# A change to a kernel

A Trainium2 kernel in raw Bass. Each change is traced through the code before it is run; then its result is given, and at the end why.

## The inputs

From the reference program:

~~~python
D_MODEL = 1024
BATCH = 1
SEQ = 512
DEPTH = 1
GDN_HEADS = 4
GDN_HEAD_DIM = 128
GDN_WIDTH = GDN_HEADS * GDN_HEAD_DIM
CONV_WIDTH = 4
CHUNK = 64
SWA_HEADS = 8
SWA_HEAD_DIM = 64
SWA_WIDTH = SWA_HEADS * SWA_HEAD_DIM
DILATED_PATTERNS = ((128, 1), (512, 4), (2048, 16))
NUM_BUCKETS = 32
MAX_DISTANCE = 2048
MIX_WIDTH = GDN_WIDTH + SWA_WIDTH
IN_SIZES = (GDN_WIDTH, GDN_WIDTH, GDN_WIDTH, GDN_WIDTH, GDN_HEADS, GDN_HEADS,
            SWA_WIDTH, SWA_WIDTH, SWA_WIDTH)
IN_COLS = sum(IN_SIZES)
D_FF = ((-(-8 * D_MODEL // 3)) + 255) // 256 * 256
RMS_EPS = 1e-6
DEPTH_2 = 2
GRID_W = 64
CTX_LEN = 256
HEAD_DIM = 64
Q_BLOCK = 128
ROPE_THETA = 10000.0
EPS = 1e-6
MIX_HALF = D_MODEL // 2
NA_HEADS = MIX_HALF // HEAD_DIM
NA_WIN_R = 8
NA_WIN_C = 16
DA_VDIM = 2 * HEAD_DIM
DA_HEADS = MIX_HALF // DA_VDIM
GQA_Q_HEADS = MIX_HALF // HEAD_DIM
GQA_KV_HEADS = GQA_Q_HEADS // 4
HY_WIDTH = MIX_HALF
HY_EMB_DIM = 33
HY_FILTER_ORDER = 64
HY_FAST_DECAY = 0.3
def setup_inputs(seed=0):
    out = dict(first_inputs(seed))
    for name, value in second_inputs(seed + 1).items():
        if name != "x":
            out[name + "_2"] = value
    return out
def setup_inputs(seed=0):
    import zlib
    import numpy as np
    out = dict(_drawn_inputs(seed))
    spreads = {}
    factors = {'ffn_conv_b_2': 7.279,
     'na_q_gain_2': 8.0,
     'na_k_gain_2': 8.0,
     'na_rpb_2': 64.0,
     'da_q_gain_2': 8.0,
     'da_k_gain_2': 8.0,
     'da_lambda_q1_2': 6.789,
     'da_lambda_k1_2': 5.757,
     'da_lambda_q2_2': 8.0,
     'da_lambda_k2_2': 8.0,
     'da_subln_gain_2': 4.798,
     'gqa_q_gain_2': 8.0,
     'gqa_k_gain_2': 8.0,
     'hy_conv_b_2': 4.462,
     'hy_b2_2': 2.732,
     'hy_freq_2': 8.0}
    for name, (base, spread) in spreads.items():
        noise = np.random.default_rng([zlib.crc32(name.encode()), seed]).standard_normal(out[name].shape)
        drawn = base * np.exp(spread * noise) if base else spread * noise
        out[name] = jnp.asarray(drawn.astype(out[name].dtype))
    for name, factor in factors.items():
        out[name] = (out[name] * factor).astype(out[name].dtype)
    return out
~~~

## The kernel

This version passes the check below. Parts that the changes do not touch are left out, as marked.

~~~python
import concourse.bass as bass
import numpy as np
from concourse import mybir
from concourse.alu_op_type import AluOpType as ALU
from contextlib import ExitStack
F32 = mybir.dt.float32
R32 = mybir.dt.float32r
ACT = mybir.ActivationFunctionType
AX = mybir.AxisListType
P = 128
D = 1024
DT = D // P
S = 512
CTX = 256
T = S + CTX
# ... lines 16 to 26 left out
EMB, ORDER = 33, 64
# ... lines 28 to 36 left out
SLOTS = 4
SPLITS = 2
CHUNKS = ((0, 6), (6, 8), (14, 8))
FFN_UNITS = 2 * FT + DT * len(CHUNKS)
LINE = 640
# ... lines 42 to 65 left out
STAGES = [
    "start", "norm1", "dil_project", "dil_attend", "gdn_project", "gdn_masks",
    "gdn_products", "gdn_invert", "gdn_apply", "gdn_scan", "gdn_out", "mix1_split", "mix1_out", "mix1_post", "norm2",
# ... lines 69 to 76 stand in the diff
    ("w_diff_qk", 8), ("w_diff_v", 4), ("w_na_qk", 8), ("w_na_v", 4), ("w_out_e", 8), ("w_ffn2", FFN_UNITS),
    ("w_gqa_qk", 5), ("w_gqa_v", 1), ("w_hy", 12), ("w_out_o", 8), ("w_ffn3", FFN_UNITS),
]
FIRST = {}
UNITS = 0
for _name, _n in STREAM:
    FIRST[_name] = UNITS
# ... lines 84 to 87 left out
        self.eng, self.own, self.n, self.at, self.per = eng, own, 0, None, 0
    def enter(self, at, per):
        self.at, self.per, self.begin = at, per, self.n
# ... lines 91 to 93 left out
        self.at = None
def link(e, ins):
    e.n += 1
    ins.then_inc(e.own, 1)
    e.eng.wait_ge(e.own, e.n if e.at is None else e.at * e.per + (e.n - e.per))
class Core:
    def __init__(self, nc, ctx, dram):
        self.nc, self.ctx, self.dram = nc, ctx, dram
        self.at = nc.sbuf_base + (-nc.sbuf_base) % 32
        self.x = self.place("x_res", DT * T).rearrange("p (t n) -> p t n", t=DT)
        h_at = self.at
        self.h_hi = self.place("act_hi", DT * T, R32).rearrange("p (t n) -> p t n", t=DT)
        self.h_flat = self.over(h_at, "act_place", DT * T)
        mix_at = self.at
        self.mix_flat = self.place("mix", DT * T)
# ... lines 109 to 111 left out
        self.big = self.place("big", 16384)
        self.lo1 = self.over(big_at + 4 * 12288, "act_lo_first", DT * S, R32).rearrange("p (t n) -> p t n", t=DT)
        self.lo2 = self.over(big_at + 4 * 9216, "act_lo_mixer", DT * T, R32).rearrange("p (t n) -> p t n", t=DT)
# ... lines 115 to 117 left out
        self.ring = self.place("ring", SLOTS * D).rearrange("p (s n) -> p s n", s=SLOTS)
        self.w_hi = self.place("w_hi", SPLITS * D, R32).rearrange("p (s n) -> p s n", s=SPLITS)
        self.w_lo = self.place("w_lo", SPLITS * D, R32).rearrange("p (s n) -> p s n", s=SPLITS)
# ... lines 121 to 127 stand in the diff
        levels_at = max(self.at, ada_at + 4 * (5 * D - CCOL["levels"][1]))
        self.at = levels_at + (-levels_at) % 32
        self.ada = self.over(ada_at, "ada_place", 5 * D).rearrange("p (s n) -> p s n", s=5)
        self.pair_probs = [self.probs.rearrange("p s n -> p (s n)"), self.over(ada_at, "pair_probs", 2 * T)]
        self.pair_turned = self.over(ada_at + 4 * 2 * T, "pair_turned", 4 * T)
        self.consts = self.place("consts", NCONST)
        self.mod_flat = self.place("mod", 2 * 96)
        self.mod = self.mod_flat.rearrange("p (l n s) -> p l n s", l=2, s=2)
        self.small = self.place("small", 128)
        self.ps = ctx.enter_context(nc.psum_tensor("ps", [P, 8 * 512], F32))
        self.sems = {}
        self.slot_landed = [self.sem(f"slot_landed_{i}") for i in range(SLOTS)]
        self.unit_done = self.sem("unit_done")
# ... lines 141 to 151 left out
    def over(self, at, name, cols, dtype=F32):
        return self.nc.alloc_sbuf_tensor_at(name, [P, cols], dtype, offset=at)[:, :]
# ... lines 154 to 157 left out
    def sem(self, name):
        if name not in self.sems:
            self.sems[name] = self.ctx.enter_context(self.nc.semaphore(name))
        return self.sems[name]
    def bank(self, b, n=512, off=0):
        return self.ps[:, b * 512 + off:b * 512 + off + n]
    def view(self, buf, off, *shape):
        n = int(np.prod(shape))
        ap = buf[:, off:off + n]
        if len(shape) == 2:
            ap = ap.rearrange("p (a b) -> p a b", a=shape[0])
        if len(shape) == 3:
            ap = ap.rearrange("p (a b c) -> p a b c", a=shape[0], b=shape[1])
        return ap
    def par(self, name, i=0, n=1):
        return self.params[:, COL[name][0] + i:COL[name][0] + i + n]
    def const(self, name, i=0, n=None):
        return self.consts[:, CCOL[name][0] + i:CCOL[name][0] + i + (n or P)]
    def after(self, eng, stage):
        eng.wait_ge(self.vector_stages, STAGES.index(stage) + 1)
        eng.wait_ge(self.scalar_stages, STAGES.index(stage) + 1)
    def slot_ready(self, eng, u, loop=None):
        more = 0 if loop is None else loop[0] * (16 * loop[1] // SLOTS)
        eng.wait_ge(self.slot_landed[u % SLOTS], more + 16 * (u // SLOTS + 1))
def stage_end(k, eng, sem, stage):
    eng.sem_inc(sem, 1)
# ... lines 184 to 196 left out
def unit_products(k, pe, buf, slot, hi, lo, blocks, widths, ready=None):
    for b in range(blocks):
# ... lines 199 to 201 left out
        col = 0
# ... lines 203 to 207 left out
def dense_tensor(k, pe, name, tiles, hi, lo, widths, evac, ready=None, nbuf=4, behind=None):
    v0 = FIRST[name]
    for j in range(tiles):
        if j >= nbuf:
            pe.wait_ge(evac, j - nbuf + 1)
        pe.wait_ge(k.lo_done, v0 + j + 1)
        unit_products(k, pe, j % nbuf, (v0 + j) % SPLITS, hi, lo, DT, widths, ready if j == 0 else None)
        if behind is not None:
            behind(j)
# ... lines 217 to 241 left out
def norm_square(k, s, name, t, src, n, sq=None):
# ... lines 243 to 251 left out
def norm_gather(k, v, name, t, n, sq=None):
    sq = k.sq if sq is None else sq
# ... lines 254 to 256 left out
def norm_root(k, s, name, n):
    s.eng.wait_ge(k.sem("norm_summed"), summed_before(name) + (1 if name in GATHERED else DT))
    if name in GATHERED:
        ins = s.eng.activation(k.small[:, 96:96 + n // P], k.bank(6, n // P), ACT.Sqrt, bias=k.eps)
    else:
        ins = s.eng.activation(k.rstd[:, 0:n], k.ps[:, 6 * 512:6 * 512 + n], ACT.Sqrt, bias=k.eps)
    ins.then_inc(k.sem("norm_rooted"), 1)
def norm_sum(k, pe, name, t, n, sq=None):
    sq = k.sq if sq is None else sq
# ... lines 266 to 268 left out
    last = pe.matmul(k.bank(6), k.const("ones_d"), sq[:, t % 2, 0:S], start=t == 0, stop=t == DT - 1)
    if n > S:
        last = pe.matmul(k.bank(7, n - S), k.const("ones_d"), sq[:, t % 2, S:n], start=t == 0, stop=t == DT - 1)
    last.then_inc(k.sem("norm_summed"), 1)
def norm_gathered_sum(k, pe, name, n, sq=None):
    sq = k.sq if sq is None else sq
# ... lines 275 to 278 left out
        last = pe.matmul(k.bank(6, 1, b), sq[:, 0, b * P:(b + 1) * P], k.const("ones_d")[:, 0:1], start=True, stop=True)
# ... lines 280 to 282 left out
        last = pe.matmul(k.ps[:, 2048 + b * P:2048 + (b + 1) * P], k.small[:, 104 + b:105 + b].broadcast_to([P, P]),
                         k.const("ident"), start=True, stop=True)
# ... lines 285 to 306 left out
def modulate_vector(k, v, name, lo, n):
    rstd = norm_rstd(k, v, name, n)
# ... lines 309 to 320 left out
def modulate_scalar(k, s, name, layer, shift0, n):
    norm_root(k, s, name, n)
    c0, bufs = DT * LOWERED.index(name), (k.sq[:, 0, 0:n], k.sq[:, 1, 0:n], k.probs[:, 0, 0:n])
    for t in range(DT):
        s.eng.wait_ge(k.sem("norm_scaled"), c0 + t + 1)
        for q, (a, b) in enumerate(((0, S), (S, n))):
            if b > a:
                ins = s.eng.activation(bufs[t % 3][:, a:b], bufs[t % 3][:, a:b], ACT.Identity,
# ... lines 329 to 333 left out
        self.k, self.name, self.tiles, self.values, self.units = k, name, tiles, values, units
# ... lines 335 to 440 left out
                    link(v, v.eng.tensor_tensor(k.probs_t[:, 0:S], k.bank(bank), k.const("sin", 0, S), ALU.mult))
                    link(v, v.eng.tensor_tensor(x[:, 0:S], x[:, 0:S], k.const("cos", 0, S), ALU.mult))
# ... lines 443 to 448 left out
    def __init__(self, k, pairs, third, before=None):
# ... lines 450 to 474 left out
        self.last = dict(pairs=self.nth(N), parted=self.first["parted"] + self.wide[N], mixed=self.first["mixed"] + joined,
                         scaled=self.first["scaled"] + 2 * N - joined, chunks=count["chunks"], act=count["act"], dve=count["dve"])
# ... lines 477 to 485 left out
        at = 2 * T * (p % 2)
        return self.k.pair_turned[:, at + a * P:at + b * P]
    def small(self, p, first, h):
        at = first + 2 * (p % 2) + h
# ... lines 490 to 554 left out
        def copy(p, first, end):
            for by, use, a, b, turned, _ in self.chunks[p][first:end]:
                if by == "act":
                    s.eng.wait_ge(self.turned, turned)
                    s.eng.copy(self.probs_turned(p, a, b), k.bank(self.turn_bank(use), (b - a) * P)).then_inc(self.copied[by], 1)
# ... lines 560 to 635 left out
    rstd = norm_rstd(k, v, name, S)
# ... lines 637 to 666 left out
    rstd = norm_rstd(k, v, name, S)
# ... lines 668 to 691 left out
        self.u0, self.ada, self.norm = FIRST[name], ada, norm
# ... lines 693 to 704 left out
        k, at = self.k, ADA * self.ada + n
# ... lines 706 to 720 left out
        k, at = self.k, ADA * self.ada + n
# ... lines 722 to 768 left out
def ffn_scalar(f, s):
    k, n = f.k, f.n
    for c, (m0, nm) in enumerate(CHUNKS):
# ... lines 772 to 776 left out
        def up(it, static):
            for a in range(2):
                m = it * 2 + (m0 + a)
                g = 2048 * a
                tmp = k.probs[:, a, 0:n]
# ... lines 782 to 809 left out
def ffn_vector(f, v):
    k, n = f.k, f.n
    for c, (m0, nm) in enumerate(CHUNKS):
        u = f.u0 + f.off(c)
        def up(it):
            for a in range(2):
                m = it * 2 + (m0 + a)
                g, val = 2048 * a, 2048 * a + 1024
                tmp = k.probs[:, a, :]
                if f.layer is not None:
                    v.eng.wait_ge(f.lin, m + 1)
                    for q, (lo, hi) in enumerate(f.parts):
# ... lines 822 to 824 left out
                        ins = v.eng.scalar_tensor_tensor(tmp[:, lo:hi - 1], k.ps[:, g + lo + 1:g + hi],
# ... lines 826 to 850 left out
        for j in range(DT):
            buf = 1024 * (j % 3)
            v.eng.wait_ge(k.unit_done, u + 2 * nm + j + 1)
            if f.layer is None:
                if c == 0:
                    ins = v.eng.tensor_copy(f.total[:, j, :], k.bank(2 * (j % 3)))
                else:
                    ins = v.eng.tensor_tensor(f.total[:, j, :], k.bank(2 * (j % 3)), f.total[:, j, :], ALU.add)
            else:
                for q, (a, b) in enumerate(f.parts):
                    ins = v.eng.scalar_tensor_tensor(k.x[:, j, a:b], k.ps[:, buf + a:buf + b],
# ... lines 862 to 968 left out
def gqa_project(k):
    q, key, val = gqa_views(k)
    return Projection(k, "w_gqa_qk", 5, "w_gqa_v", 1, P, val, 28, 8, turned=0, jobs=
                      [(q[:, t, 0:S], k.const("heads64"), k.par("gqa_q"), "eps_query", float(HD), True) for t in range(4)]
                      + [(key[:, 0, :], k.const("heads64"), k.par("gqa_k"), "eps", 1.0, True)])
# ... lines 974 to 995 stand in the diff
    return k.small[:, col:col + 16].rearrange("p (b h) -> p h b", h=GH)
def chunk_mat(k, n, blocks):
# ... lines 998 to 1015 left out
def start_scalar(k, s):
    s.eng.wait_ge(k.loaded, 32)
    s.eng.wait_ge(k.sem("lam_sums"), 1)
    s.eng.activation(k.small[:, 114:116], k.bank(7, 2), ACT.Exp).then_inc(k.sem("lam_exps"), 1)
    s.eng.wait_ge(k.sem("lam_exps"), 1)
def values_vector(k, v, name, units, dst, width, blocks):
    v.eng.wait_ge(k.unit_done, FIRST[name] + units)
    for b in range(blocks):
        link(v, v.eng.tensor_copy(dst[:, b, :], k.bank(b, width)))
def dil_project_tensor(k, pe):
    dense_tensor(k, pe, "w_dil_qk", 8, k.h_hi, k.lo1, (S,), k.sem("dil_project_evac"), (k.sem("norm_lo"), 0))
# ... lines 1027 to 1031 left out
        last = pe.matmul(k.ps[0:8, b * 512:b * 512 + n], k.consts[0:1, CCOL["ones"][0]:CCOL["ones"][0] + 8],
                         logs[:, off:off + n], start=False, stop=True)
# ... lines 1034 to 1042 left out
def dil_project_scalar(k, s):
    q, key, _, _ = dil_views(k)
    evac = k.sem("dil_project_evac")
    for j in range(8):
        s.eng.wait_ge(k.unit_done, FIRST["w_dil_qk"] + j + 1)
        split_ahead(k, s, FIRST["w_dil_qk"] + j + 1 + SPLITS)
        src = k.bank(2 * (j % 4))
# ... lines 1050 to 1058 left out
def gdn_project_tensor(k, pe):
# ... lines 1060 to 1063 left out
        last = products(pe, k.ps[0:GATES, 512:2 * 512], (k.w_hi[:, slot, w], k.w_lo[:, slot, w]),
                        (k.h_hi[:, b, 0:S], k.lo1[:, b, 0:S]), b == 0, b == DT - 1)
    last.then_inc(k.unit_done, 1)
    def behind(j):
# ... lines 1068 to 1075 left out
def gdn_project_scalar(k, s):
# ... lines 1077 to 1092 left out
    for j in range(16):
# ... lines 1094 to 1096 left out
        src = k.bank(2 * (j % 4))
# ... lines 1098 to 1107 left out
def gdn_project_vector(k, v):
    x = gdn_views(k)["qkvg"]
    v.eng.wait_ge(k.unit_done, FIRST["w_gdn_gates"] + 1)
    for j in range(12):
        gdn_gates_vector(k, v, j)
        v.eng.wait_ge(k.sem("gdn_lin"), j + 1)
        for back in (1, 2, 3):
            ins = v.eng.scalar_tensor_tensor(x[:, j, back:S], k.bank(2 * (j % 4), S - back), k.par("conv_w", 4 * j + 3 - back),
# ... lines 1116 to 1136 left out
        link(s, s.eng.activation(soft, soft, ACT.Exp, scale=-1.0))
        s.eng.activation(soft, soft, ACT.Ln, bias=k.par("one")[DECAYS]).then_inc(k.sem("gates_exp"), 1)
# ... lines 1139 to 1169 left out
        for row, at, bank in ((y, DECAYS, 1), (beta, slice(0, GH), 3)):
# ... lines 1171 to 1181 left out
        for bank, tile, left in ((0, 8 + h, "masks_v_left"), (1, 4 + h, "masks_k_left")):
# ... lines 1183 to 1207 left out
        link(v, v.eng.tensor_tensor(m["at"][:, blk, :], m["at"][:, blk, :], chunk_mat(k, UPTO, 4), ALU.mult))
# ... lines 1209 to 1227 left out
        for dst, src in ((m["a"][:, blk, :], small_bank(k, base)), (m["at"][:, blk, :], small_bank(k, base + 1)),
                         (m["egc"][:, h, :], k.bank(base + 2))):
# ... lines 1230 to 1373 left out
def gdn_scan_vector(k, v):
    m = gdn_views(k)
    for n in range(S // CHUNK):
        r = slice(CHUNK * (n % 2), CHUNK * (n % 2) + CHUNK)
        for h in range(GH):
            v.eng.wait_ge(k.sem("scan_read"), GH * n + h + 1)
            v.eng.tensor_tensor(m["v_new"][r, h, :], m["u"][r, 4 * h + n // 2, :], k.ps[r, (4 + h) * 512:(4 + h) * 512 + P],
                                ALU.subtract).then_inc(k.sem("scan_new"), 1)
        for h in range(GH):
            v.eng.wait_ge(k.sem("scan_added"), GH * n + h + 1)
            v.eng.scalar_tensor_tensor(m["state"][:, h, :], m["state"][:, h, :],
                                       m["egc"][:, h, CHUNK * n + CHUNK - 1:CHUNK * (n + 1)], k.bank(4 + h, P, P),
                                       ALU.mult, ALU.add).then_inc(k.sem("scan_state"), 1)
    v.eng.wait_ge(k.sem("scan_state"), GH * (S // CHUNK))
def gdn_out_scalar(k, s):
    s.eng.wait_ge(k.sem("scan_made"), 1)
    for h in range(GH):
        if h >= 2:
            s.eng.wait_ge(k.sem("gdn_out_sums"), h - 1)
        s.eng.activation(k.sq[:, h % 2, 0:S], k.bank(h), ACT.Square).then_inc(k.sem("gdn_out_squares"), 1)
    s.eng.wait_ge(k.sem("gdn_out_sums"), GH)
    s.eng.activation(k.small[:, 16:32], k.bank(4, 16), ACT.Sqrt, bias=k.eps).then_inc(k.sem("gdn_out_roots"), 1)
# ... lines 1396 to 1411 left out
def gdn_out_vector(k, v):
# ... lines 1413 to 1416 left out
    v.eng.reciprocal(k.small[:, 32:48], k.small[:, 16:32]).then_inc(k.sem("gdn_out_inverted"), 1)
# ... lines 1418 to 1423 left out
def mix1_out_vector(k, v):
    m = k.view(k.big, 0, DT, S)
    for j in range(DT):
        v.eng.wait_ge(k.unit_done, FIRST["w_out1"] + j + 1)
        v.eng.tensor_copy(m[:, j, :], k.bank(2 * (j % 3))).then_inc(k.sem("mix1_evac"), 1)
        v.eng.wait_ge(k.sem("mix1_evac"), j + 1)
        if j >= 2:
            norm_gather(k, v, "mix1_post", j - 1, S)
    norm_gather(k, v, "mix1_post", DT - 1, S)
# ... lines 1433 to 1468 stand in the diff
def hy_net_vector(k, v, n):
    r = slice(0, ORDER)
    arg, turns = k.probs[r, 1, 0:S], k.sq[r, 0, 0:S]
    v.eng.wait_ge(k.sem("hy_layer"), n + 1)
    link(v, v.eng.tensor_scalar(arg, k.ps[r, 512:512 + S], k.par("hy_b", n)[r], k.par("hy_freq")[r], ALU.add, ALU.mult))
    link(v, v.eng.tensor_scalar(turns, arg, 1.0 / (2.0 * np.pi), ROUND, ALU.mult, ALU.add))
    link(v, v.eng.tensor_scalar(turns, turns, ROUND, None, ALU.subtract))
# ... lines 1476 to 1585 stand in the diff
    d = k.dram
    for half, landed in enumerate(k.x_loaded):
        tiles = slice(half * DT // 2, (half + 1) * DT // 2)
        sp.dma_start(k.x[:, tiles, 0:S], d["x"][:, tiles, :]).then_inc(landed, 16)
    sp.dma_start(k.params[:, :], d["params"]).then_inc(k.loaded, 16)
    early, late = CCOL["levels"][1], CCOL["na_mask"][0]
    sp.dma_start(k.consts[:, early:late], d["consts"][:, early:late]).then_inc(k.loaded, 16)
    for name, n in STREAM:
        u0 = FIRST[name]
        def load(a, it=0):
# ... lines 1596 to 1602 stand in the diff
                    load(a, it)
        for a in range(looped * SLOTS, n):
            if name == "w_out_e" and a == SLOTS + SPLITS:
                k.after(sp, "na_project")
                for t in (1, 2, 3):
                    load_na_bias(k, sp, t)
# ... lines 1609 to 1614 stand in the diff
                    .then_inc(k.sem("dil_bias"), 16)
            load(a)
            if u0 + a == SLOTS - 1:
                for dst, src in ((k.consts[:, 0:early], d["consts"][:, 0:early]),
                                 (k.consts[:, late:NCONST], d["consts"][:, late:NCONST]), (k.x[:, :, S:T], d["ctx"])):
                    sp.dma_start(dst, src).then_inc(k.loaded_late, 16)
    k.after(sp, "ffn3")
    sp.dma_start(d["out"], k.x[:, :, 0:S]).then_inc(k.sem("out_written"), 16)
    sp.wait_ge(k.sem("out_written"), 16)
def gpsimd_program(k, pool):
    def lower(a, it=0):
        pool.wait_ge(k.hi_done, it * SLOTS + (a + 1))
        pool.tensor_tensor(k.w_lo[:, a % SPLITS, :], k.ring[:, a % SLOTS, :], k.w_hi[:, a % SPLITS, :].bitcast(F32),
                           ALU.subtract).then_inc(k.lo_done, 1)
# ... lines 1629 to 1637 left out
    done = 0
    for stage, values, units in (("dil", "w_dil_v", 4), ("diff", "w_diff_v", 4), ("na", "w_na_v", 4),
                                 ("gqa", "w_gqa_v", 1)):
        lower_units(done, FIRST[values] + units + SPLITS)
        done = FIRST[values] + units + SPLITS
        k.pairs[stage].gpsimd(pool)
    lower_units(done, UNITS)
def load_distance_tables(k, act):
    hot, d = k.sem("dil_tables"), k.dram
    act.dma_start(k.big[0:BUCKETS, 10240:10240 + LINE], d["buckets"]).then_inc(hot, 16)
    act.dma_start(k.big[0:BUCKETS, 10880:10888], d["rel_bias"]).then_inc(hot, 16)
    act.dma_start(k.big[0:1, 10888:10888 + LINE], d["log_counts"]).then_inc(hot, 16)
def load_na_bias(k, sp, t):
    wide = 2 * GRID_W - 1
    for h in (2 * t, 2 * t + 1):
        for a in range(2):
# ... lines 1654 to 1668 stand in the diff
    norm_gathered_sum(k, pe, "norm1", S)
    dil_project_tensor(k, pe)
    k.after(pe, "dil_project")
# ... lines 1672 to 1689 left out
    dense_tensor(k, pe, "w_out1", DT, k.h_hi, k.mix_lo, (S,), k.sem("mix1_evac"), mix_lower("mix1"), nbuf=3)
# ... lines 1691 to 1703 left out
    dense_tensor(k, pe, "w_out_e", DT, k.h_hi, k.mix_lo, (S, CTX), k.sem("mix_e_evac"), mix_lower("mix_e"), nbuf=3)
    norm_gathered_sum(k, pe, "mod_f0", T)
    ffn_tensor(Ffn(k, "w_ffn2", 0, T, 1, "mod_a1"), pe, norm_lo("mod_f0"))
    gqa_project(k).tensor(pe, k.lo2, norm_lo("mod_a1"))
# ... lines 1708 to 1721 stand in the diff
    norm_gathered_sum(k, pe, "mod_f1", S)
    ffn_tensor(Ffn(k, "w_ffn3", 1, S, None, None), pe, norm_lo("mod_f1"))
def scalar_program(k, act):
    s = Serial(act, k.sem("scalar_own"))
    end = lambda stage: stage_end(k, act, k.scalar_stages, stage)
# ... lines 1727 to 1786 left out
    ffn_scalar(Ffn(k, "w_ffn2", 0, T, 1, "mod_a1"), s)
    end("ffn2")
    modulate_scalar(k, s, "mod_a1", 1, 0, T)
# ... lines 1790 to 1808 stand in the diff
    along_scalar(k, s, "w_out_o", k.sem("mix_o_evac"), "mod_f1", k.x, S)
    end("mix_o_out")
# ... lines 1811 to 1814 left out
def vector_program(k, dve):
    v = Serial(dve, k.sem("vector_own"))
    end = lambda stage: stage_end(k, dve, k.vector_stages, stage)
# ... lines 1818 to 1820 left out
    for landed in k.x_loaded:
        dve.wait_ge(landed, 16)
# ... lines 1823 to 1880 left out
    end("gqa_project")
    k.pairs["gqa"].vector(v)
# ... lines 1883 to 1893 stand in the diff
    end("mix_o_split")
    residual_vector(k, v, "w_out_o", 1, S, k.sem("mix_o_evac"), "mod_f1")
# ... lines 1896 to 1949 left out
    return np.concatenate([out[name] for name, _ in CONSTS], axis=1)
# ... lines 1951 to 1960 left out
def hyena_tables():
# ... lines 1962 to 1964 left out
    w = f(2.0 * np.pi) * np.arange(S, dtype=f)[:, None] / f(S)
    freq = np.linspace(1e-4, bands - 1, bands, dtype=f)[None, :]
# ... lines 1967 to 1977 stand in the diff
    return np.ascontiguousarray(a.reshape(nt * (kt // blocks), P, blocks * P))
def by_input(w):
# ... lines 1980 to 1984 left out
    return np.stack([a, b], axis=1).reshape(2 * len(a), P, D)
# ... lines 1986 to 2065 left out
def kernel(**inputs):
# ... lines 2067 to 2069 left out
    arrays, dram = {}, {}
# ... lines 2071 to 2073 left out
        dram[name] = handle if name in ("rpb", "cond_rows") else handle.ap()
    dram["lines"] = nc.dram_tensor("bias_lines", (8, LINE), F32)
    dram["out"] = nc.dram_tensor("out_0", (P, DT, S), F32, kind="ExternalOutput").ap()
# ... lines 2077 to 2080 left out
~~~

## The check

Each version is built for the chip and then run in the instruction-level simulator with its race detector on. The run must end, and the outputs must be finite and agree with the reference within bounds. A version can fail by a data race, a semaphore race, a deadlock, NaN or inf, wrong values, a read of memory that it has not written, or a refusal by the build. The simulator fills memory that was never written with NaN and refuses most reads of bytes that still belong to an earlier tile.

## Change 1, to the kernel above

~~~diff
--- before.py
+++ after.py
@@ -69,8 +69,7 @@
     "ffn1", "ffn1_post",
     "mod_a0", "diff_project", "diff_attend", "na_project", "na_attend",
     "mix_e_split", "mix_e_out", "mod_f0", "ffn2",
-    "mod_a1", "gqa_project", "gqa_attend", "hy_project", "hy_turn", "hy_taps", "hy_forward",
-    "hy_inverse", "mix_o_split", "mix_o_out", "mod_f1", "ffn3", "end",
+    "mod_a1", "gqa_project", "gqa_attend", "hy_project", "hy_inverse", "mix_o_split", "mix_o_out", "mod_f1", "ffn3", "end",
 ]
 STREAM = [
     ("w_dil_qk", 8), ("w_dil_v", 4), ("w_gdn_gates", 1), ("w_gdn", 16), ("w_out1", 8), ("w_ffn1", FFN_UNITS),
@@ -121,7 +120,7 @@
         self.probs = self.place("probs", 2 * T).rearrange("p (s n) -> p s n", s=2)
         self.params = self.place("params", NPARAM)
         self.eps = self.par("eps")
-        ada_at = self.at
+        ada_at = self.ada_at = self.at
         self.sq = self.place("sq", 2 * T).rearrange("p (s n) -> p s n", s=2)
         self.rstd = self.place("rstd", T)
         self.probs_t = self.place("probs_t", T)
@@ -974,22 +973,30 @@
 def hy_views(k):
     b = {}
     b["x"] = k.view(k.big, 0, 12, S)
-    b["z"] = k.view(k.big, 6144, 4, S)
-    b["even"] = k.view(k.big, 8192, 4, S)
-    b["odd"] = k.view(k.big, 10240, 4, S)
-    b["yc"] = k.view(k.big, 12288, 4, S)
-    b["ys"] = k.view(k.big, 14336, 4, S)
-    b["w4"] = k.big[0:ORDER, 12288:12288 + D]
     b["w1"] = k.big[0:EMB, 6144:6144 + ORDER]
     b["w2"] = k.big[0:ORDER, 6208:6208 + ORDER]
     b["w3"] = k.big[0:ORDER, 6272:6272 + ORDER]
     b["feats"] = k.big[0:EMB, 6400:6400 + S]
-    b["cos"] = k.view(k.h_flat, 0, 4, S)
-    b["sin"] = k.view(k.h_flat, 2048, 4, S)
-    b["decay"] = k.view(k.h_flat, 4096, 4, S)
-    b["inverse_cos"] = b["decay"]
-    b["inverse_sin"] = b["sin"]
+    b["even"] = k.view(k.big, 6912, 4, S)
+    b["odd"] = k.over(k.ada_at + 4 * 4 * T, "hy_odd", 4 * S).rearrange("p (t n) -> p t n", t=4)
+    b["w4"] = k.big[0:ORDER, 15360:15360 + D]
+    b["decay"] = k.view(k.mix_flat, 4 * T, 4, S)
+    b["tables"] = k.x[:, :, S:T]
+    b["kc"] = k.view(k.big, 9216, 2, 2, S)
+    b["ks"] = k.view(k.big, 11264, 2, 2, S)
+    b["inverse"] = k.view(k.big, 13312, 2, 4, CTX)
+    b["z"] = k.view(k.h_flat, 0, 4, S)
+    b["zc"] = k.view(k.h_flat, 2048, 2, S)
+    b["zs"] = k.view(k.h_flat, 3072, 2, S)
+    b["yc"] = k.view(k.big, 6144, 2, S)
+    b["ys"] = k.view(k.big, 7168, 2, S)
+    b["part"] = k.view(k.big, 15360, 2, S)
+    b["uw"] = (k.view(k.h_flat, 4096, 4, S), k.view(k.h_flat, 0, 4, S))
     return b
+def odd_banks(n):
+    return 2 * n + 1
+def even_banks(n):
+    return 2 * n
 def spread(ap, n):
     return ap.unsqueeze(2).broadcast_to([ap.shape[0], ap.shape[1], n])
 def by_head(k, col):
@@ -1433,36 +1440,50 @@
 def hy_project_scalar(k, s):
     x = hy_views(k)["x"]
     for j in range(12):
+        if j in (2, 4, 6):
+            hy_net_scalar(k, s, j // 2 - 1)
         s.eng.wait_ge(k.unit_done, FIRST["w_hy"] + j + 1)
         split_ahead(k, s, FIRST["w_hy"] + j + 1 + SPLITS)
-        if j in (3, 6, 9):
-            hy_net_scalar(k, s, j // 3 - 1)
         s.eng.activation(x[:, j, :], k.bank(2 * (j % 4)), ACT.Identity, bias=k.par("hy_conv_b", j),
                          scale=k.par("hy_conv_w", 3 * j + 1)).then_inc(k.sem("hy_lin"), 1)
         s.eng.wait_ge(k.sem("hy_lin"), j + 1)
 def hy_project_vector(k, v):
     x = hy_views(k)["x"]
     for j in range(12):
-        if j in (2, 5, 8):
-            hy_net_vector(k, v, j // 3)
+        if j in (1, 3, 5):
+            hy_net_vector(k, v, j // 2)
+        if 7 <= j < 11:
+            hy_taps_vector(k, v, j - 7)
         v.eng.wait_ge(k.sem("hy_lin"), j + 1)
         link(v, v.eng.scalar_tensor_tensor(x[:, j, 1:S], k.bank(2 * (j % 4), S - 1), k.par("hy_conv_w", 3 * j),
                                           x[:, j, 1:S], ALU.mult, ALU.add))
         v.eng.scalar_tensor_tensor(x[:, j, 0:S - 1], k.bank(2 * (j % 4), S - 1, 1), k.par("hy_conv_w", 3 * j + 2),
                                    x[:, j, 0:S - 1], ALU.mult, ALU.add).then_inc(k.sem("hy_taps_done"), 1)
         v.eng.wait_ge(k.sem("hy_taps_done"), j + 1)
-    for t in range(4):
-        link(v, v.eng.tensor_tensor(x[:, 8 + t, :], x[:, 8 + t, :], x[:, 4 + t, :], ALU.mult))
-def hy_net_tensor(k, pe, j):
+        if j >= 8:
+            v.eng.tensor_tensor(x[:, j, :], x[:, j, :], x[:, j - 4, :], ALU.mult).then_inc(k.sem("hy_z_made"), 1)
+            v.eng.wait_ge(k.sem("hy_z_made"), j - 7)
+def hy_project_tensor(k, pe, j):
     b = hy_views(k)
-    if j == 1:
+    if j == 0:
         pe.wait_ge(k.sem("hy_net_loaded"), 64)
         pe.matmul(k.ps[0:ORDER, 512:512 + S], b["w1"], b["feats"], start=True, stop=True).then_inc(k.sem("hy_layer"), 1)
     for n, w in ((1, "w2"), (2, "w3")):
-        if j == 3 * n + 1:
+        if j == 2 * n:
             pe.wait_ge(k.sem("hy_sin"), n)
             pe.matmul(k.ps[0:ORDER, 512:512 + S], b[w], k.probs[0:ORDER, 0, 0:S], start=True, stop=True)\
                 .then_inc(k.sem("hy_layer"), 1)
+    if 6 <= j < 10:
+        t = j - 6
+        if t == 0:
+            pe.wait_ge(k.sem("hy_sin"), 3)
+            pe.wait_ge(k.sem("hy_tables"), 32)
+        if t >= 2:
+            pe.wait_ge(k.sem("hy_taps_made"), t - 1)
+        hid = k.probs[0:ORDER, 0, 0:S].rearrange("p (n two) -> p two n", two=2)[:, t // 2, (t % 2) * P:(t % 2 + 1) * P]
+        for half, bank in enumerate((3, 5) if t % 2 == 0 else (7, 1)):
+            last = pe.matmul(k.bank(bank), hid, b["w4"][:, half * S:(half + 1) * S], start=True, stop=True)
+        last.then_inc(k.sem("hy_raw"), 1)
 def hy_net_scalar(k, s, n):
     s.eng.wait_ge(k.sem("hy_reduced"), n + 1)
     s.eng.activation(k.probs[0:ORDER, 0, 0:S], k.probs[0:ORDER, 1, 0:S], ACT.Sin).then_inc(k.sem("hy_sin"), 1)
@@ -1476,110 +1497,132 @@
     link(v, v.eng.scalar_tensor_tensor(arg, turns, -TWO_PI_HI, arg, ALU.mult, ALU.add))
     link(v, v.eng.scalar_tensor_tensor(arg, turns, -TWO_PI_LO, arg, ALU.mult, ALU.add))
     v.eng.tensor_scalar(arg, arg, PI_IN, -PI_IN, ALU.min, ALU.max).then_inc(k.sem("hy_reduced"), 1)
-def hy_turn_tensor(k, pe):
+def hy_taps_vector(k, v, t):
     b = hy_views(k)
-    for t in range(4):
-        if t >= 2:
-            pe.wait_ge(k.sem("hy_z_kept"), t - 1)
-        for c in range(4):
-            last = pe.transpose(k.bank(6 + t % 2, P, c * P), b["x"][:, 8 + c, t * P:(t + 1) * P], k.const("ident"))
-        last.then_inc(k.sem("hy_z_turned"), 1)
-def hy_turn_scalar(k, s):
-    b = hy_views(k)
-    for t in range(4):
-        s.eng.wait_ge(k.sem("hy_z_turned"), t + 1)
-        s.eng.copy(b["z"][:, t, :], k.bank(6 + t % 2)).then_inc(k.sem("hy_z_kept"), 1)
-    s.eng.wait_ge(k.sem("hy_z_kept"), 4)
-def hy_taps_tensor(k, pe):
-    b = hy_views(k)
-    pe.wait_ge(k.sem("hy_tables"), 32)
-    def sums(t):
-        pe.wait_ge(k.sem("hy_sizes"), t + 1)
-        for c in range(4):
-            last = pe.matmul(k.bank(4 + c, 1), k.sq[:, t % 2, c * P:(c + 1) * P], k.const("ones")[:, 0:1],
-                             start=t == 0, stop=t == 3)
-        last.then_inc(k.sem("hy_summed"), 1)
-    for t in range(4):
-        if t >= 2:
-            pe.wait_ge(k.sem("hy_taps_made"), t - 1)
-        hid = k.probs[0:ORDER, 0, t * P:(t + 1) * P]
-        pe.matmul(k.bank(2 * (t % 2)), hid, b["w4"][:, 0:S], start=True, stop=True)
-        pe.matmul(k.bank(2 * (t % 2) + 1), hid, b["w4"][:, S:2 * S], start=True, stop=True).then_inc(k.sem("hy_raw"), 1)
-        if t >= 1:
-            sums(t - 1)
-    sums(3)
-def hy_taps_vector(k, v):
-    b = hy_views(k)
-    v.eng.wait_ge(k.sem("hy_tables"), 32)
-    fwd, bwd = k.rstd[:, 0:S], k.probs_t[:, 0:S]
-    for t in range(4):
-        v.eng.wait_ge(k.sem("hy_raw"), t + 1)
-        link(v, v.eng.tensor_tensor(fwd, k.bank(2 * (t % 2)), b["decay"][:, t, :], ALU.mult))
-        if t == 0:
-            link(v, v.eng.scalar_tensor_tensor(bwd, k.bank(1), k.par("hy_first"), b["decay"][:, 0, :], ALU.mult, ALU.mult))
-        else:
-            link(v, v.eng.tensor_tensor(bwd, k.bank(2 * (t % 2) + 1), b["decay"][:, t, :], ALU.mult))
-        link(v, v.eng.tensor_tensor(b["even"][:, t, :], fwd, bwd, ALU.add))
-        link(v, v.eng.tensor_tensor(b["odd"][:, t, :], fwd, bwd, ALU.subtract))
-        v.eng.scalar_tensor_tensor(fwd, fwd, -1.0, fwd, ALU.mult, ALU.max).then_inc(k.sem("hy_taps_made"), 1)
-        v.eng.wait_ge(k.sem("hy_taps_made"), t + 1)
-        link(v, v.eng.scalar_tensor_tensor(bwd, bwd, -1.0, bwd, ALU.mult, ALU.max))
-        if t >= 2:
-            v.eng.wait_ge(k.sem("hy_summed"), t - 1)
-        v.eng.tensor_tensor(k.sq[:, t % 2, 0:S], fwd, bwd, ALU.add).then_inc(k.sem("hy_sizes"), 1)
-        v.eng.wait_ge(k.sem("hy_sizes"), t + 1)
-    v.eng.wait_ge(k.sem("hy_summed"), 4)
-    for c in range(4):
-        link(v, v.eng.reciprocal(k.small[:, 124 + c:125 + c], k.bank(4 + c, 1)))
-def hy_forward_tensor(k, pe):
-    b = hy_views(k)
-    pe.wait_ge(k.sem("hy_transforms"), 32)
-    for f in range(4):
-        if f >= 2:
-            pe.wait_ge(k.sem("hy_product"), f - 1)
-        col = slice(f * P, (f + 1) * P)
-        for n, (table, src) in enumerate((("cos", "z"), ("sin", "z"), ("cos", "even"), ("sin", "odd"))):
-            for t in range(4):
-                last = pe.matmul(k.bank(4 * (f % 2) + n), b[table][:, t, col], b[src][:, t, :], start=t == 0, stop=t == 3)
-        last.then_inc(k.sem("hy_bins"), 1)
-def hy_forward_scalar(k, s):
-    for f in range(4):
-        s.eng.wait_ge(k.sem("hy_bins"), f + 1)
-        if f >= 1:
-            s.eng.wait_ge(k.sem("hy_product"), f)
-        link(s, s.eng.copy(k.sq[:, 0, 0:S], k.bank(4 * (f % 2))))
-        s.eng.copy(k.sq[:, 1, 0:S], k.bank(4 * (f % 2) + 1)).then_inc(k.sem("hy_bins_kept"), 1)
-        s.eng.wait_ge(k.sem("hy_bins_kept"), f + 1)
-def hy_forward_vector(k, v):
-    b = hy_views(k)
-    zc, zs, tmp = k.sq[:, 0, 0:S], k.sq[:, 1, 0:S], k.rstd[:, 0:S]
-    for f in range(4):
-        kc, ks = k.bank(4 * (f % 2) + 2), k.bank(4 * (f % 2) + 3)
-        yc, ys = b["yc"][:, f, :], b["ys"][:, f, :]
-        v.eng.wait_ge(k.sem("hy_bins_kept"), f + 1)
-        link(v, v.eng.tensor_tensor(yc, zc, kc, ALU.mult))
-        link(v, v.eng.tensor_tensor(tmp, zs, ks, ALU.mult))
-        link(v, v.eng.tensor_tensor(yc, yc, tmp, ALU.subtract))
-        link(v, v.eng.tensor_tensor(ys, zc, ks, ALU.mult))
-        link(v, v.eng.tensor_tensor(tmp, zs, kc, ALU.mult))
-        v.eng.tensor_tensor(ys, ys, tmp, ALU.add).then_inc(k.sem("hy_product"), 1)
-        v.eng.wait_ge(k.sem("hy_product"), f + 1)
+    fwd, bwd, sizes = k.rstd[:, 0:S], k.probs_t[:, 0:S], k.sq[:, 1, 0:S]
+    raw = (3, 5) if t % 2 == 0 else (7, 1)
+    v.eng.wait_ge(k.sem("hy_raw"), t + 1)
+    link(v, v.eng.tensor_tensor(fwd, k.bank(raw[0]), b["decay"][:, t, :], ALU.mult))
+    if t == 0:
+        ins = v.eng.scalar_tensor_tensor(bwd, k.bank(raw[1]), k.par("hy_first"), b["decay"][:, t, :], ALU.mult, ALU.mult)
+    else:
+        ins = v.eng.tensor_tensor(bwd, k.bank(raw[1]), b["decay"][:, t, :], ALU.mult)
+    ins.then_inc(k.sem("hy_taps_made"), 1)
+    v.eng.wait_ge(k.sem("hy_taps_made"), t + 1)
+    v.eng.tensor_tensor(b["even"][:, t, :], fwd, bwd, ALU.add)
+    link(v, v.eng.tensor_tensor(b["odd"][:, t, :], fwd, bwd, ALU.subtract))
+    link(v, v.eng.scalar_tensor_tensor(fwd, fwd, -1.0, fwd, ALU.mult, ALU.max))
+    link(v, v.eng.scalar_tensor_tensor(bwd, bwd, -1.0, bwd, ALU.mult, ALU.max))
+    if t == 0:
+        link(v, v.eng.tensor_tensor(sizes, fwd, bwd, ALU.add))
+    else:
+        link(v, v.eng.tensor_tensor(sizes, sizes, fwd, ALU.add))
+        link(v, v.eng.tensor_tensor(sizes, sizes, bwd, ALU.add))
+    if t == 3:
+        v.eng.sem_inc(k.sem("hy_sizes"), 1)
+def hy_transform_tensor(k, pe, f, cos_src, sin_src, bank):
+    tables, col = hy_views(k)["tables"], slice(f * P, (f + 1) * P)
+    for n in range(4):
+        src = cos_src if n < 2 else sin_src
+        for tile in range(2):
+            last = pe.matmul(k.bank(bank(n)), tables[:, 2 * n + tile, col], src[:, 2 * (n % 2) + tile, :],
+                             start=tile == 0, stop=tile == 1)
+    return last
 def hy_inverse_tensor(k, pe):
     b = hy_views(k)
-    for n, (src, table) in enumerate((("yc", "inverse_cos"), ("ys", "inverse_sin"))):
-        pe.wait_ge(k.sem("hy_" + table), 16)
+    pe.wait_ge(k.sem("hy_transforms"), 16)
+    pe.wait_ge(k.sem("hy_sizes"), 1)
+    pe.wait_ge(k.sem("hy_taps_done"), 9)
+    for c in range(4):
+        last = pe.matmul(k.bank(0, 1, c), k.sq[:, 1, c * P:(c + 1) * P], k.const("ones")[:, 0:1], start=True, stop=True)
+    last.then_inc(k.sem("hy_summed"), 1)
+    hy_transform_tensor(k, pe, 0, b["even"], b["odd"], odd_banks).then_inc(k.sem("hy_kernel_bins"), 1)
+    pe.wait_ge(k.sem("hy_taps_done"), 12)
+    pe.wait_ge(k.sem("hy_sized"), 1)
+    hy_transform_tensor(k, pe, 1, b["even"], b["odd"], even_banks).then_inc(k.sem("hy_kernel_bins"), 1)
+    pe.wait_ge(k.sem("hy_kernel_kept"), 1)
+    for c in range(4):
+        pe.wait_ge(k.sem("hy_z_made"), c + 1)
+        z = b["x"][:, 8 + c, :].rearrange("p (n two) -> p two n", two=2)
+        for t in range(4):
+            last = pe.transpose(k.bank(odd_banks(c), P, t * P), z[:, t // 2, (t % 2) * P:(t % 2 + 1) * P], k.const("ident"))
+        last.then_inc(k.sem("hy_z_turned"), 1)
+    pe.wait_ge(k.sem("hy_kernel_kept"), 2)
+    pe.wait_ge(k.sem("hy_z_kept"), 4)
+    hy_transform_tensor(k, pe, 0, b["z"], b["z"], even_banks).then_inc(k.sem("hy_bins"), 1)
+    hy_transform_tensor(k, pe, 1, b["z"], b["z"], odd_banks).then_inc(k.sem("hy_bins"), 1)
+    pe.wait_ge(k.sem("hy_inverse_loaded"), 16)
+    for f in range(2):
+        pe.wait_ge(k.sem("hy_product"), f + 1)
         for c in range(4):
-            for f in range(4):
-                last = pe.matmul(k.bank(c), b[src][:, f, c * P:(c + 1) * P], b[table][:, f, :],
-                                 start=n == 0 and f == 0, stop=n == 1 and f == 3, skip_group_check=True)
-            if n == 1:
+            for e in range(2):
+                for n in range(2):
+                    last = pe.matmul(k.bank(even_banks(c), CTX, e * CTX), b["uw"][f][:, 2 * n + e, c * P:(c + 1) * P],
+                                     b["inverse"][:, f, 2 * n + e, :], start=f == 0 and n == 0, stop=f == 1 and n == 1,
+                                     skip_group_check=True)
+            if f == 1:
                 last.then_inc(k.sem("hy_back"), 1)
+def hy_inverse_scalar(k, s):
+    b = hy_views(k)
+    for f, bank in enumerate((odd_banks, even_banks)):
+        s.eng.wait_ge(k.sem("hy_kernel_bins"), f + 1)
+        if f:
+            s.eng.wait_ge(k.sem("hy_kernel_kept"), f)
+        else:
+            s.eng.wait_ge(k.sem("hy_summed"), 1)
+        link(s, s.eng.copy(k.sq[:, 0, 0:S], k.bank(bank(0))))
+        s.eng.copy(k.sq[:, 1, 0:S], k.bank(bank(2))).then_inc(k.sem("hy_kernel_left"), 1)
+    for c in range(4):
+        s.eng.wait_ge(k.sem("hy_z_turned"), c + 1)
+        s.eng.copy(b["z"][:, :, c * P:(c + 1) * P], k.bank(odd_banks(c)).rearrange("p (t n) -> p t n", t=4))\
+            .then_inc(k.sem("hy_z_kept"), 1)
+    for f, bank in enumerate((even_banks, odd_banks)):
+        s.eng.wait_ge(k.sem("hy_bins"), f + 1)
+        if f:
+            s.eng.wait_ge(k.sem("hy_spectrum"), f)
+        else:
+            s.eng.wait_ge(k.sem("hy_kernel_kept"), 2)
+        link(s, s.eng.copy(k.sq[:, 0, 0:S], k.bank(bank(0))))
+        s.eng.copy(k.sq[:, 1, 0:S], k.bank(bank(2))).then_inc(k.sem("hy_bins_left"), 1)
+    s.eng.wait_ge(k.sem("hy_bins_left"), 2)
+def hy_mirror_vector(k, v, c, si, bank, done):
+    v.eng.tensor_tensor(c[:, 0, :], k.sq[:, 0, 0:S], k.bank(bank(1)), ALU.add)
+    v.eng.tensor_tensor(c[:, 1, :], k.sq[:, 0, 0:S], k.bank(bank(1)), ALU.subtract)
+    v.eng.tensor_tensor(si[:, 0, :], k.sq[:, 1, 0:S], k.bank(bank(3)), ALU.add)
+    v.eng.tensor_tensor(si[:, 1, :], k.bank(bank(3)), k.sq[:, 1, 0:S], ALU.subtract).then_inc(done, 1)
 def hy_inverse_vector(k, v):
-    x = hy_views(k)["x"]
+    b = hy_views(k)
+    x = b["x"]
+    v.eng.wait_ge(k.sem("hy_summed"), 1)
+    v.eng.reciprocal(k.small[:, 124:128], k.bank(0, 4)).then_inc(k.sem("hy_sized"), 1)
+    v.eng.wait_ge(k.sem("hy_sized"), 1)
+    for f, bank in enumerate((odd_banks, even_banks)):
+        v.eng.wait_ge(k.sem("hy_kernel_left"), f + 1)
+        hy_mirror_vector(k, v, b["kc"][:, f], b["ks"][:, f], bank, k.sem("hy_kernel_kept"))
+        v.eng.wait_ge(k.sem("hy_kernel_kept"), f + 1)
+    zc, zs, yc, ys, part = b["zc"], b["zs"], b["yc"], b["ys"], b["part"]
+    for f, bank in enumerate((even_banks, odd_banks)):
+        kc, ks, uw = b["kc"][:, f], b["ks"][:, f], b["uw"][f]
+        v.eng.wait_ge(k.sem("hy_bins_left"), f + 1)
+        hy_mirror_vector(k, v, zc, zs, bank, k.sem("hy_spectrum"))
+        v.eng.wait_ge(k.sem("hy_spectrum"), f + 1)
+        v.eng.tensor_tensor(yc, zc, kc, ALU.mult)
+        link(v, v.eng.tensor_tensor(part, zs, ks, ALU.mult))
+        link(v, v.eng.tensor_tensor(yc, yc, part, ALU.subtract))
+        v.eng.tensor_tensor(ys, zc, ks, ALU.mult)
+        link(v, v.eng.tensor_tensor(part, zs, kc, ALU.mult))
+        link(v, v.eng.tensor_tensor(ys, ys, part, ALU.add))
+        v.eng.tensor_tensor(uw[:, 0, :], yc[:, 0, :], yc[:, 1, :], ALU.add)
+        v.eng.tensor_tensor(uw[:, 1, :], yc[:, 0, :], yc[:, 1, :], ALU.subtract)
+        v.eng.tensor_tensor(uw[:, 2, :], ys[:, 0, :], ys[:, 1, :], ALU.subtract)
+        v.eng.tensor_tensor(uw[:, 3, :], ys[:, 0, :], ys[:, 1, :], ALU.add).then_inc(k.sem("hy_product"), 1)
+        v.eng.wait_ge(k.sem("hy_product"), f + 1)
     for c in range(4):
         out = k.mix[:, 4 + c, 0:S]
         v.eng.wait_ge(k.sem("hy_back"), c + 1)
-        link(v, v.eng.tensor_scalar(out, k.bank(c), k.small[:, 124 + c:125 + c], None, ALU.mult))
+        link(v, v.eng.tensor_scalar(out.rearrange("p (n two) -> p two n", two=2),
+                                    k.bank(even_banks(c)).rearrange("p (two n) -> p two n", two=2),
+                                    k.small[:, 124 + c:125 + c], None, ALU.mult))
         link(v, v.eng.scalar_tensor_tensor(out, x[:, 8 + c, :], k.par("hy_skip", c), out, ALU.mult, ALU.add))
         link(v, v.eng.tensor_tensor(out, out, x[:, c, :], ALU.mult))
 def sync_program(k, sp):
@@ -1596,7 +1639,7 @@
             if u0 + a >= SLOTS:
                 sp.wait_ge(k.lo_done, it * SLOTS + (u0 + a - SLOTS + 1))
             sp.dma_start(k.ring[:, (u0 + a) % SLOTS, :], d[name][it * SLOTS + a]).then_inc(k.slot_landed[(u0 + a) % SLOTS], 16)
-        looped = n // SLOTS if u0 >= SLOTS and n >= 3 * SLOTS else 0
+        looped = n // SLOTS if u0 >= SLOTS and n > 3 * SLOTS else 0
         if looped:
             with sp.Fori(0, looped) as it:
                 for a in range(SLOTS):
@@ -1609,6 +1652,12 @@
             if name == "w_na_qk" and a == SLOTS + SPLITS:
                 k.after(sp, "diff_attend")
                 load_na_bias(k, sp, 0)
+            if name == "w_hy" and a == SLOTS + SPLITS:
+                k.after(sp, "gqa_project")
+                load_hyena(k, sp)
+            if name == "w_out_o" and a == SPLITS:
+                sp.wait_ge(k.unit_done, FIRST["w_hy"] + 12)
+                sp.dma_start(hy_views(k)["inverse"], d["idft"]).then_inc(k.sem("hy_inverse_loaded"), 16)
             if name == "w_gdn_gates":
                 sp.wait_ge(k.sem("dil_lines_out"), 16)
                 sp.dma_start(dil_views(k)[3], bass.AP(k.dram["lines"], 0, [[1, P], [LINE, 8], [1, S]]))\
@@ -1654,15 +1703,12 @@
             sp.dma_start(na_bias(k)[h][GRID_W * a:GRID_W * (a + 1), :, :],
                          bass.AP(k.dram["rpb"], (h * 15 + a) * wide, [[1, GRID_W], [wide, 14], [1, GRID_W]]))\
                 .then_inc(k.sem(f"na_bias_{t}"), 16)
-def load_hyena_net(k, act):
+def load_hyena(k, sp):
     b, d = hy_views(k), k.dram
-    for name, src in (("w1", "hy_w1"), ("w2", "hy_w2"), ("w3", "hy_w3"), ("feats", "feats")):
-        act.dma_start(b[name], d[src]).then_inc(k.sem("hy_net_loaded"), 16)
-def load_hyena_tables(k, act):
-    b, d = hy_views(k), k.dram
-    for name, src, landed in (("w4", "hy_w4", "hy_tables"), ("decay", "decay", "hy_tables"),
-                              ("cos", "dft_cos", "hy_transforms"), ("sin", "dft_sin", "hy_transforms")):
-        act.dma_start(b[name], d[src]).then_inc(k.sem(landed), 16)
+    for name, src, landed in (("w1", "hy_w1", "hy_net_loaded"), ("w2", "hy_w2", "hy_net_loaded"), ("w3", "hy_w3", "hy_net_loaded"),
+                              ("feats", "feats", "hy_net_loaded"), ("w4", "hy_w4", "hy_tables"), ("decay", "decay", "hy_tables"),
+                              ("tables", "dft", "hy_transforms")):
+        sp.dma_start(b[name], d[src]).then_inc(k.sem(landed), 16)
 def tensor_program(k, pe):
     start_tensor(k, pe)
     k.after(pe, "start")
@@ -1708,14 +1754,7 @@
     k.after(pe, "gqa_project")
     k.pairs["gqa"].tensor(pe)
     k.after(pe, "gqa_attend")
-    dense_tensor(k, pe, "w_hy", 12, k.h_hi, k.lo2, (S,), k.sem("hy_taps_done"), behind=lambda j: hy_net_tensor(k, pe, j))
-    k.after(pe, "hy_project")
-    hy_turn_tensor(k, pe)
-    k.after(pe, "hy_turn")
-    hy_taps_tensor(k, pe)
-    k.after(pe, "hy_taps")
-    hy_forward_tensor(k, pe)
-    k.after(pe, "hy_forward")
+    dense_tensor(k, pe, "w_hy", 12, k.h_hi, k.lo2, (S,), k.sem("hy_taps_done"), behind=lambda j: hy_project_tensor(k, pe, j))
     hy_inverse_tensor(k, pe)
     k.after(pe, "hy_inverse")
     dense_tensor(k, pe, "w_out_o", DT, k.h_hi, k.mix_lo, (S,), k.sem("mix_o_evac"), mix_lower("mix_o"), nbuf=3)
@@ -1790,19 +1829,11 @@
     end("mod_a1")
     gqa_project(k).scalar(s)
     end("gqa_project")
-    load_hyena_net(k, act)
     k.pairs["gqa"].scalar(s)
     end("gqa_attend")
     hy_project_scalar(k, s)
     end("hy_project")
-    load_hyena_tables(k, act)
-    hy_turn_scalar(k, s)
-    end("hy_turn")
-    end("hy_taps")
-    act.dma_start(hy_views(k)["inverse_cos"], k.dram["idft_cos"]).then_inc(k.sem("hy_inverse_cos"), 16)
-    hy_forward_scalar(k, s)
-    end("hy_forward")
-    act.dma_start(hy_views(k)["inverse_sin"], k.dram["idft_sin"]).then_inc(k.sem("hy_inverse_sin"), 16)
+    hy_inverse_scalar(k, s)
     end("hy_inverse")
     mix_split_scalar(k, s, "mix_o", S)
     end("mix_o_split")
@@ -1883,11 +1914,6 @@
     end("gqa_attend")
     hy_project_vector(k, v)
     end("hy_project")
-    end("hy_turn")
-    hy_taps_vector(k, v)
-    end("hy_taps")
-    hy_forward_vector(k, v)
-    end("hy_forward")
     hy_inverse_vector(k, v)
     end("hy_inverse")
     mix_split_vector(k, v, "mix_o", S)
@@ -1967,11 +1993,14 @@
     feats = np.concatenate([t, np.cos(freq * w), -np.sin(freq * w)], axis=1).T
     deltas = np.linspace(np.log(1e-2) / 1.5, np.log(1e-2) / 0.3, HALF, dtype=f)
     decay = np.exp(-t * np.abs(deltas))
-    angle = np.pi / (2 * S) * ((2 * np.arange(S)[None, :] + 1) * np.arange(S)[:, None] % (4 * S))
-    tiles = lambda a: np.ascontiguousarray(a.reshape(4, P, -1).transpose(1, 0, 2).astype(f))
-    return {"feats": np.ascontiguousarray(feats.astype(f)), "decay": tiles(decay),
-            "dft_cos": tiles(np.cos(angle)), "dft_sin": tiles(np.sin(angle)),
-            "idft_cos": tiles(np.cos(angle).T / S), "idft_sin": tiles(np.sin(angle).T / S)}
+    token = (2 * (P * np.arange(2)[None, :, None] + np.arange(P)[None, None, :]) + np.arange(2)[:, None, None]).reshape(4, P)
+    half = np.arange(CTX)
+    angle = np.pi / (2 * S) * ((2 * half[None, None, :] + 1) * token[:, :, None] % (4 * S))
+    forward = np.concatenate([np.cos(angle), np.sin(angle)])
+    back = np.stack([np.cos(angle), np.sin(angle)]).reshape(4, CTX, 2, P) / S
+    return {"feats": np.ascontiguousarray(feats.astype(f)), "decay": np.ascontiguousarray(decay[token].transpose(1, 0, 2).astype(f)),
+            "dft": np.ascontiguousarray(forward.transpose(1, 0, 2).astype(f)),
+            "idft": np.ascontiguousarray(back.transpose(3, 2, 0, 1).astype(f))}
 def by_output(w, blocks=DT):
     kt, nt = w.shape[0] // P, w.shape[1] // P
     a = w.reshape(kt // blocks, blocks, P, nt, P).transpose(3, 0, 2, 1, 4)
~~~

### Trace

1. Hunks in order.
- STAGES loses hy_turn, hy_taps and hy_forward.
- `self.ada_at` is recorded; no address moves.
- `hy_views` is laid out anew over big, h_flat, mix_flat, x[:, :, S:T] and the ada area. Odd and even bank helpers are added.
- hy_project: net layers at j=0, 2, 4 and taps at j=6..9 on PE (banks 3,5 / 7,1). The Vector side moves to j=1, 3, 5 and j=7..10. `hy_z_made` is added.
- Turn, taps and forward stages are replaced by `hy_inverse_*`, a half-size transform with mirror arithmetic.
- sync: `looped` becomes `n > 3 * SLOTS`; loads sit at w_hy a=6 and w_out_o a=2.
- The programs lose the removed calls; `hyena_tables` makes parity-ordered tables.

2. Does the new `looped` unbalance the ring? Only w_hy has n=12. It had 3 trips of 4 and is now unrolled. `load(a)` waits `lo_done` u0+a-3 and increments the same slot, so the counts match.

3. Can the sp waits deadlock? At w_hy a=6 sp waits for gqa_project. That stage splits through FIRST["w_gqa_v"]+1+2, which is w_hy units 0 and 1, already loaded. At w_out_o a=2 sp waits for `unit_done` FIRST["w_hy"]+12. The splits at j=10 and j=11 need w_out_o units 0 and 1, loaded as a=0 and a=1 before that wait. No cycle.

4. Net and taps order.
- PE j=0 gives hy_layer 1. Vector at j=1 gives hy_reduced 1, Scalar at j=2 gives hy_sin 1, and PE `behind(2)` waits for 1.
- Layer 2: Vector j=3, Scalar j=4, PE j=4. Layer 3: Vector j=5, Scalar j=6, PE j=6 waits `hy_sin` 3.
- Scalar at j=6 needs only unit 5 done beforehand. PE at unit 6 needs lo_done for 7 units, split at Scalar j=4.
- Taps t=0 on Vector (j=7) needs hy_raw 1 from PE j=6. PE t=2 (j=8) waits taps_made 1 and t=3 waits 2, both made at Vector j=7 and j=8 without later PE work. The chain advances.

5. Are the DMA targets free?
- w1..feats at big 6144..6912 is where the old net load went at the same stage.
- lo2 is big 9216..15360 (DT*T = 6144 columns), so w4 at 15360..16384 misses it.
- decay is mix_flat 3072..5120, tiles 4 onward of a T-strided mix. Hyena writes tiles 4..7 only after the taps. The tables use the context columns of x; the later calls shown take S columns.
- The bodies of `gqa_views` and the attention class are left out, so their use of w4's bytes cannot be confirmed here.
- `inverse` at 13312..15360 lies in lo2, and the `unit_done` wait covers the last w_hy read of it.

6. `odd` runs from ada_at plus 3072 floats to plus 5120, exactly the end of `ada_place`; sq, rstd and probs_t end at 3072. It stays inside the reserved overlay. even is 6912..8960, below lo2.

7. Unlinked Vector operations: `even` is written without an increment, then `odd` is linked. The Trainium skill's tensor engine page gives Vector a strict FIFO queue, so odd's completion covers even, and `hy_sizes` follows linked work. In the product, `yc` is followed by the linked `part` before `yc - part`. The same reasoning holds there.

8. PSUM before the inverse.
- Sums use bank 0 after taps_done 9 (unit 8 was bank 0).
- Kernel f=0 uses banks 1,3,5,7 after hy_sizes, hence after all raw reads. Kernel f=1 uses 0,2,4,6 after taps_done 12 and hy_sized.
- Transposes into odd banks wait kernel_kept 1. z bins f=0 wait kernel_kept 2; f=1 is covered by z_kept 4.
- Scalar's overwrite of sq[:, 1] waits hy_summed. Its f=1 copies wait kernel_kept 1 or hy_spectrum 1. No open access is found.

9. Arithmetic of the mirror. Bin 511-k has angle pi*t - a: cos keeps its sign for even t and flips for odd; sin flips for even and keeps for odd. The code forms E+O, E-O, sE+sO and sO-sE, which agrees. uw[0..3] = yc0+yc1, yc0-yc1, ys0-ys1, ys0+ys1 are indexed 2n+e, and idft is (bin, f, 2n+e, 256). That agrees too. Tile 0 partition 0 is still token 0 for `hy_first`.

10. Overlays in the inverse: uw[1] reuses z at h_flat 0..2048 and is written after hy_bins_left 2, so both z transforms have read it. yc and ys cover even after kernel bins 2. part covers w4 after the taps. These are ordered.

11. Do two accumulation groups share a bank across f? Output is `k.bank(even_banks(c), CTX, e * CTX)`: e=0 takes columns 0..255 and e=1 takes 256..511 of one 2 KiB bank. The flag is `start=f == 0 and n == 0`. For c=0, bank 0:
- f=0 e=0 n=0: start, clears the bank's bits, writes and sets 0..255.
- f=0 e=0 n=1: adds on 0..255.
- f=0 e=1 n=0: start again. By the Trainium skill's PSUM page, the start clears bits over the entire bank in the quadrants written, so columns 0..255 lose their bits while keeping data. 256..511 are written and set.
- f=0 e=1 n=1: adds on 256..511.
- f=1 e=0 n=0: no start, bits of 0..255 clear, so it overwrites the f=0 partial sum.
- f=1 e=0 n=1: adds. f=1 e=1: bits set, adds properly.

12. Does anything rescue it? All f=0 products for c=0..3 precede f=1, and each c repeats the same pattern in banks 2, 4 and 6. `skip_group_check=True` silences the group check. The old loop had one group per bank, and so one start. Here even tokens of all 512 Hyena channels lose bins 0..127 and their mirrors 384..511, half the spectrum including the lowest frequencies. The values stay finite and feed `out` in mix tiles 4..7, then the w_out_o projection.

13. Final copies: even_banks(c) viewed "p (two n)" go to out "p (n two)", token 2n+e, one PSUM input with stride-2 SBUF writes. Legal and correctly placed, so the fault reaches every even token unmasked.

14. Weighing: no race, cycle or unwritten read follows from the printed lines. The second start in each inverse bank is certain on every schedule and should give finite, wrong even tokens. The forecast is wrong values.

Verdict before the run: it gives wrong values (chance of passing: 6 in 100).

### Result

The version read memory that it had not written, or went out of bounds.

~~~text
RuntimeError: Attempt to read data for sbuf tensor hy_odd_11339 (id: 45) accessed memory that's potentially conflicting with
  - hy_odd_20228 (line 152, 
~~~

## Trying a fix

The message refuses a read through handle `hy_odd_11339` because its bytes conflict with `hy_odd_20228`, allocated at line 152, in `over`; the rest is cut. The change set this off with `b["odd"] = k.over(...)` in `hy_views`. Each call of `hy_views` allocates another tensor at one address. `hy_taps_vector` calls it per tile and writes `odd` through its own handles; `hy_inverse_tensor` reads the bytes through a different one. Bounds and order, as in step 6, are not the fault. The writers and the reader need one handle, made in `Core.__init__` like the other overlays; no other printed view function allocates. Step 11's separate fault would show next: the start for `e` equal to 1 clears the half of `e` equal to 0 mid-sum. Closing each group before the next starts mends it.

~~~diff
--- before.py
+++ after.py
@@ -130,4 +130,5 @@
         self.pair_probs = [self.probs.rearrange("p s n -> p (s n)"), self.over(ada_at, "pair_probs", 2 * T)]
         self.pair_turned = self.over(ada_at + 4 * 2 * T, "pair_turned", 4 * T)
+        self.hy_odd = self.over(ada_at + 4 * 4 * T, "hy_odd", 4 * S).rearrange("p (t n) -> p t n", t=4)
         self.consts = self.place("consts", NCONST)
         self.mod_flat = self.place("mod", 2 * 96)
@@ -979,5 +980,5 @@
     b["feats"] = k.big[0:EMB, 6400:6400 + S]
     b["even"] = k.view(k.big, 6912, 4, S)
-    b["odd"] = k.over(k.ada_at + 4 * 4 * T, "hy_odd", 4 * S).rearrange("p (t n) -> p t n", t=4)
+    b["odd"] = k.hy_odd
     b["w4"] = k.big[0:ORDER, 15360:15360 + D]
     b["decay"] = k.view(k.mix_flat, 4 * T, 4, S)
@@ -1553,14 +1554,12 @@
     hy_transform_tensor(k, pe, 1, b["z"], b["z"], odd_banks).then_inc(k.sem("hy_bins"), 1)
     pe.wait_ge(k.sem("hy_inverse_loaded"), 16)
-    for f in range(2):
-        pe.wait_ge(k.sem("hy_product"), f + 1)
-        for c in range(4):
-            for e in range(2):
+    pe.wait_ge(k.sem("hy_product"), 2)
+    for c in range(4):
+        for e in range(2):
+            for f in range(2):
                 for n in range(2):
                     last = pe.matmul(k.bank(even_banks(c), CTX, e * CTX), b["uw"][f][:, 2 * n + e, c * P:(c + 1) * P],
-                                     b["inverse"][:, f, 2 * n + e, :], start=f == 0 and n == 0, stop=f == 1 and n == 1,
-                                     skip_group_check=True)
-            if f == 1:
-                last.then_inc(k.sem("hy_back"), 1)
+                                     b["inverse"][:, f, 2 * n + e, :], start=f == 0 and n == 0, stop=f == 1 and n == 1)
+        last.then_inc(k.sem("hy_back"), 1)
 def hy_inverse_scalar(k, s):
     b = hy_views(k)
~~~

All accesses to `odd` now share one handle, at the same bytes, so the conflict should go. Each inverse half is summed and stopped before the other half starts, so a cleared bit can no longer lose a partial sum. Waiting for `hy_product` 2 adds no cycle, since no product waits for the inverse. The remaining risk is that `odd` reaches column 5120, possibly over early constants in left-out lines, or that a later overlay fault was hidden. A pass is likelier than not. Chance of passing: 77 in 100.

The patched version passed the check.

The run confirms that one handle for `odd` cures the fault for the check; the patched version was not run on a chip. It does not show that "Step 11's separate fault would show next". By the PSUM page the regrouping saves the partial sums, but the wait for `hy_product` 2 gives up overlapping inverse work with the second product. Starting only at `e` equal to 0 would keep that overlap. That `odd` reaches the first columns of `consts` follows from `levels_at`, but for its rounding; which constants lie there, and whether they are still needed, rests on left-out lines.

## Why change 1 failed

For most reads the check accepts only bytes last written under the same tensor; equal addresses are not enough. That follows from the message together with the passing run. Before the change, `even` and `odd` in `hy_views` were views of `k.big`, a tensor placed once, so every call led to the same tensor.

By the code the writes and reads hit the same bytes, ordered by `hy_sizes`, so this fault alone would not harm a chip (not run).

On a chip. Only the checker objects to this; by the code and the pages no harm to the result on a chip follows (not run).

The trace in hindsight. Step 6 stopped short. It checked only that `odd` covers 3072 to 5120 floats of the ada area, which is right, and never asked under which tensor the bytes are written and read. The printed body of `over` and the new call of it in `hy_views` showed the question. The claim in step 14 that no unwritten read follows let it pass, and the forecast of wrong values missed the actual refusal.

Steps 11 and 12 apply the rule of the Trainium skill's PSUM page: a second first matmul clears the bits of the whole bank in the quadrants written. How `start` is lowered is not printed. A pass in the simulator would not clear the old grouping for a chip, where the question stays open (not run).

To carry over. When a change puts an address-based allocation inside a helper that several programs call, check that the writer and the reader hold the same tensor, since equal addresses do not satisfy this simulator's ownership check.
